# A change to a kernel

A Trainium2 kernel in raw Bass. Each change is traced through the code before it is run; then its result is given, and at the end why.

## The inputs

From the reference program:

~~~python
D_MODEL = 2048
BATCH = 1
SEQ = 256
DEPTH = 1
CHUNK = 64
D_MIX = D_MODEL
D_CONV = D_MIX // 2
D_SSM = D_MIX - D_CONV
CONV_WIDTH = 31
SSM_GROUP = 16
SSM_GROUPS = D_SSM // SSM_GROUP
SSM_STATE = 64
N_MEM = 256
MEM_HEADS = 4
MEM_HEAD_DIM = D_MODEL // MEM_HEADS
PEER_HEADS = 8
PEER_KEYS = 128
PEER_EXPERTS = PEER_KEYS * PEER_KEYS
PEER_DKEY = 128
PEER_HALF = PEER_DKEY // 2
PEER_TOPK = 16
PEER_BLOCK = 128
EPS = 1e-6
F32 = jnp.float32
DEPTH_2 = 2
N_EVEN = (DEPTH_2 + 1) // 2
N_ODD = DEPTH_2 // 2
MEM_LEN = 256
Q_BLOCK = 128
GDN_HEADS = 8
GDN_DK = 128
GDN_DV = 128
GDN_CONV = 5
GDN_CHUNK = 64
GDN_CONV_CH = GDN_HEADS * (2 * GDN_DK + GDN_DV)
DIFF_HEADS = 8
DIFF_DQK = 64
DIFF_DV = 128
SWA_HEADS = 8
SWA_KV_HEADS = 2
SWA_DH = 128
WINDOW = 128
MLA_HEADS = 8
MLA_NOPE = 128
MLA_ROPE = 64
MLA_DV = 128
MLA_KV_RANK = 512
ROPE_BASE = 10000.0
MEM_DH = 128
REL_BUCKETS = 32
REL_MAX_DIST = 128
REL_HEADS = 8
EV_IN = sum(EV_SPLITS)
OD_IN = sum(OD_SPLITS)
F32_2 = jnp.float32
def setup_inputs(seed=0):
    out = dict(first_inputs(seed))
    for name, value in second_inputs(seed + 1).items():
        if name != "x":
            out[name + "_2"] = value
    return out
def setup_inputs(seed=0):
    import zlib
    import numpy as np
    out = dict(_drawn_inputs(seed))
    spreads = {}
    factors = {'conv_ln_b': 3.838,
     'ssm_lam_re': 8.0,
     'norm_mem_g': 7.945,
     'mem_norm_g': 6.363,
     'mem_2': 3.137,
     'ev_norm_2': 7.563,
     'ev_gdn_norm_2': 8.0,
     'ev_diff_qnorm_2': 8.0,
     'ev_diff_knorm_2': 8.0,
     'ev_diff_lambda_2': 8.0,
     'ev_diff_subln_2': 8.0,
     'ev_mem_norm_2': 8.0,
     'ev_mem_w_kv_2': 4.212,
     'ev_mem_qnorm_2': 8.0,
     'ev_mem_knorm_2': 8.0,
     'od_norm_2': 8.0,
     'od_swa_qnorm_2': 8.0,
     'od_swa_knorm_2': 8.0,
     'od_swa_sink_2': 8.0,
     'od_mla_kv_norm_2': 8.0,
     'od_mla_qnorm_2': 8.0,
     'od_mla_knorm_2': 8.0,
     'od_mem_norm_2': 8.0,
     'od_mem_w_kv_2': 4.242,
     'od_mem_qnorm_2': 8.0,
     'od_mem_knorm_2': 8.0}
    for name, (base, spread) in spreads.items():
        noise = np.random.default_rng([zlib.crc32(name.encode()), seed]).standard_normal(out[name].shape)
        drawn = base * np.exp(spread * noise) if base else spread * noise
        out[name] = jnp.asarray(drawn.astype(out[name].dtype))
    for name, factor in factors.items():
        out[name] = (out[name] * factor).astype(out[name].dtype)
    return out
~~~

## The kernel

This version passes the check below. Parts that the changes do not touch are left out, as marked.

~~~python
from contextlib import ExitStack
import concourse.bass as bass
import numpy as np
from concourse import mybir
P = 128
SEQ = 256
TILES = SEQ // P
DM = 2048
DC = DM // P
WIDE = 512
EPS = 1e-6
D_CONV = 1024
# ... lines 13 to 15 left out
PAIRS = 1024 // (2 * GROUP_IN)
HEADS1, HEAD1_DIM = 4, 512
PEER_HEADS, PEER_KEYS, PEER_HALF, TOPK = 8, 128, 64, 16
# ... lines 19 to 25 left out
KV_RANK = 512
# ... lines 27 to 75 left out
class Stage:
# ... lines 77 to 91 left out
    def sem(self, name):
        Stage.spent.append(self.nc.alloc_semaphore(f"{self.name}_{name}"))
        return Stage.spent[-1]
    def sb(self, name, shape, dtype=F32):
        return self.stack.enter_context(self.nc.sbuf_tensor(f"{self.name}_{name}", shape, dtype))
    def ps(self, name, shape):
        return self.stack.enter_context(self.nc.psum_tensor(f"{self.name}_{name}", shape, F32))
# ... lines 99 to 101 left out
    def __init__(self, eng, sem, settled=None):
        self.eng, self.sem, self.settled, self.n, self.turn = eng, sem, settled, 0, 0
# ... lines 104 to 110 left out
        before = self.n
# ... lines 112 to 128 left out
class WeightRing:
    SLOTS = 4
    BLOCKS = 2
    LOOPED = 8
    def __init__(self, nc, stack, jobs):
        self.jobs = jobs
        shape = [P, self.SLOTS, self.BLOCKS, WIDE]
        self.ring = stack.enter_context(nc.sbuf_tensor("weight_ring", shape, F32))
        self.leading, self.trailing = (
            stack.enter_context(nc.sbuf_tensor(f"weights_{x}", shape, F32R)) for x in ("leading", "trailing"))
        self.landed = [stack.enter_context(nc.semaphore(f"weights_landed{s}")) for s in range(self.SLOTS)]
        self.split = stack.enter_context(nc.semaphore("weights_split"))
        self.freed = stack.enter_context(nc.semaphore("weights_freed"))
# ... lines 142 to 146 left out
    def source(self, job, c):
        w = self.jobs[job][1]
        piece = w[c] if isinstance(c, int) else w[bass.ds(c, 1)].rearrange("a p n -> p (a n)")
# ... lines 150 to 160 left out
    def rest(self, sp, job):
# ... lines 162 to 182 left out
        sb = lambda name, shape, dt=F32: stack.enter_context(nc.sbuf_tensor(name, shape, dt))
        self.consts = sb("consts", [P, N_CONSTS])
        self.cols = sb("cols", [P, N_COLS])
# ... lines 186 to 235 left out
def feature_norm(k, src, chunks, gain, dst, fetch=None):
    nc = k.nc
    with Stage(nc, "norm") as s:
        sq, scale, sums = s.sb("sq", [P, chunks, SEQ]), s.sb("scale", [P, SEQ]), s.ps("sums", [P, WIDE])
        squared, summed, inverted, step = (s.sem(n) for n in ("squared", "summed", "inverted", "step"))
# ... lines 241 to 270 left out
        self.nc, self.led = nc, s.sem("led")
# ... lines 272 to 277 left out
    def __init__(self, gain, scale, made=False):
        self.gain, self.scale, self.made = gain, scale, made
def linear(k, ring, src, dst, residual=False, tokens=False, parts=None, norm=None, fetch=None):
# ... lines 281 to 289 left out
    with Stage(nc, f"lin_{name}") as s:
# ... lines 291 to 293 left out
        taken = s.sem("taken")
        splitter = Splitter(nc, s)
        leads = 0 if not split_here else blocks if norm else 1
        if summing:
            sq, sums = s.sb("sq", [P, 2, 2, SEQ]), s.ps("sums", [P, WIDE])
            squared, summed, scaled, step = (s.sem(x) for x in ("squared", "summed", "scaled", "step"))
# ... lines 300 to 302 left out
        def piece(n, c):
            g = n * per + (first + c)
            return g, (first + c if loops else g) % slots
# ... lines 306 to 316 left out
        with s.block() as block:
# ... lines 318 to 324 left out
            def _(pe):
# ... lines 326 to 329 left out
                for n, half in tile_list(pe):
                    pe.wait_ge(taken, n + 1)
                    for c in range(per):
                        g, b = piece(n, c)
                        pe.wait_ge(ring.split, g + 1)
                        for sub in range(TILES if tokens else 4):
                            for j in range(blocks):
                                begin, end = c + j == 0, c == per - 1 and j == blocks - 1
                                feat = parts[:, c * blocks + j]
                                high, low = ring.leading[:, b, j], ring.trailing[:, b, j]
                                here = slice(sub * P, (sub + 1) * P)
                                if tokens:
                                    pairs = ((feat[:, 0, here], high), (feat[:, 1, here], high), (feat[:, 0, here], low))
                                else:
                                    pairs = ((high[:, here], feat[:, 0]), (high[:, here], feat[:, 1]), (low[:, here], feat[:, 0]))
                                    begin = begin and sub % 2 == 0
# ... lines 346 to 380 left out
            def _(dve):
                v = nc.vector
                def take(n, half):
                    dve.wait_ge(ring.freed, n * per + (first + per))
                    if tokens:
                        cols = bass.ds(n * WIDE, WIDE) if not isinstance(n, int) else slice(n * WIDE, (n + 1) * WIDE)
# ... lines 387 to 396 left out
                    elif norm:
# ... lines 398 to 400 left out
                        v.tensor_tensor(out, scale, acc[:, half], ALU.mult).then_inc(taken, 1)
                    else:
                        v.tensor_copy(out, acc[:, half]).then_inc(taken, 1)
# ... lines 404 to 407 left out
                dve.sem_inc(taken, 2)
                if summing:
                    ch = Chain(dve, step)
                for n, half in tile_list(dve):
                    for c in range(per):
                        if first_tile(n) and split_here:
                            here = slice(c * blocks, (c + 1) * blocks)
                            if norm:
                                for j in range(blocks):
                                    at = c * blocks + j
                                    dve.wait_ge(splitter.led, c * (leads + 1) + (j + 1))
# ... lines 419 to 423 left out
                        splitter.on_vector(dve, c * (leads + 1) + leads if first_tile(n) else n * per + (leads * per + c),
                                           ring.ring[:, b], ring.leading[:, b], ring.trailing[:, b]).then_inc(ring.split, 1)
                        if summing and second_tile(n):
                            if c == min(1, per - 1):
                                dve.wait_ge(summed, per)
# ... lines 429 to 434 left out
class LinearBeside:
    def __init__(self, k, ring, s, src, dst, tokens=False):
        self.k, self.ring, self.src, self.dst, self.tokens = k, ring, src, dst, tokens
# ... lines 438 to 447 left out
    def on_tensor(self, pe, n, pieces):
        nc, ring, per = self.k.nc, self.ring, self.per
        for c in pieces:
# ... lines 451 to 454 left out
            for sub in range(TILES if self.tokens else 4):
                for j in range(ring.BLOCKS):
                    feat, weight = self.src[:, c * ring.BLOCKS + j], ring.ring[:, b, j]
                    here = slice(sub * P, (sub + 1) * P)
                    still, moving = (feat[:, here], weight) if self.tokens else (weight[:, here], feat)
                    mm = nc.tensor.matmul(self.acc[:, sub, 0:WIDE if self.tokens else SEQ], still, moving, start=c + j == 0,
                                          stop=c == per - 1 and j == ring.BLOCKS - 1)
            mm.then_inc(ring.freed, 1)
    def on_scalar(self, act, n, pieces):
        nc = self.k.nc
        for c in pieces:
            act.wait_ge(self.ring.freed, self.position(n, c)[0] + 1)
            act.sem_inc(self.ring.split, 1)
            if c == self.per - 1:
# ... lines 469 to 472 left out
                nc.scalar.activation(out, self.acc[:, :, 0:WIDE if self.tokens else SEQ], ACT.Copy).then_inc(self.beside_taken, 1)
def head_norm(k, src, chunks, heads_per_chunk, width, gain, rope=None, here=None, fetch=None):
# ... lines 475 to 477 left out
    with Stage(nc, "hnorm") as s:
        sq, scale = s.sb("sq", [P, chunks, SEQ]), s.sb("scale", [P, n, copies] if copies else [P, n])
        if rope:
            squared_rope, rope_src, rope_out, rope_gain = rope
            pairs = squared_rope.shape[1]
            sq_rope = s.sb("sq_rope", [P, pairs, SEQ])
        sums, row = s.ps("sums", [P, WIDE]), s.ps("row", [P, chunks, SEQ])
        squared, summed, inverted, spread, step = (s.sem(x) for x in ("squared", "summed", "inverted", "spread", "step"))
# ... lines 486 to 488 left out
        with s.block() as block:
            if fetch:
                @block.sync
                def _(sp):
                    for to, found in fetch[1]:
                        sp.dma_start(to[:], found).then_inc(fetch[0], 16)
# ... lines 495 to 504 left out
            def _(pe):
# ... lines 506 to 517 left out
                mm.then_inc(summed, 1)
# ... lines 519 to 530 left out
            def _(dve):
                ch = Chain(dve, step)
                dve.wait_ge(summed, 1)
# ... lines 534 to 560 left out
def to_tokens(k, src, dst, chunks):
    nc = k.nc
    with Stage(nc, "turn") as s:
        turned = s.ps("turned", [P, 4, 4, P])
        made, taken = s.sem("made"), s.sem("taken")
        groups = [(t, c) for t in range(TILES) for c in range(0, chunks, 4)]
        with s.block() as block:
            @block.tensor
            def _(pe):
                for n, (t, c) in enumerate(groups):
                    if n >= 4:
                        pe.wait_ge(taken, n - 3)
# ... lines 573 to 576 left out
            def _(dve):
                for n, (t, c) in enumerate(groups):
                    w = min(4, chunks - c)
                    dve.wait_ge(made, n + 1)
                    nc.vector.tensor_copy(dst[:, t, c * P:(c + w) * P], turned[:, n % 4, 0:w]).then_inc(taken, 1)
def from_tokens_add(k, src, dst):
    nc = k.nc
    with Stage(nc, "back") as s:
        turned = s.ps("turned", [P, 4, 2, SEQ])
        made, taken = s.sem("made"), s.sem("taken")
        with s.block() as block:
            @block.tensor
            def _(pe):
                for n in range(DC // 2):
                    if n >= 4:
                        pe.wait_ge(taken, n - 3)
# ... lines 593 to 599 left out
            def _(dve):
                for n in range(DC // 2):
                    dve.wait_ge(made, n + 1)
                    here = dst[:, 2 * n:2 * n + 2]
                    nc.vector.tensor_tensor(here, here, turned[:, n % 4], ALU.add).then_inc(taken, 1)
def causal_conv(k, ring, proj, out, h, key):
    nc = k.nc
    chunks, pad = D_CONV // P, CONV_WIDTH - 1
    with Stage(nc, "conv") as s:
        mixed = s.sb("mixed", [P, chunks, pad + SEQ])
        sq, scale, mean = s.sb("sq", [P, chunks, SEQ]), s.sb("scale", [P, TILES]), s.sb("mean", [P, SEQ])
# ... lines 611 to 613 left out
        opened, step, summed = s.sem("opened"), s.sem("step"), s.sem("summed")
# ... lines 615 to 618 left out
        with s.block() as block:
# ... lines 620 to 623 left out
            def _(act):
                act.sem_inc(keys.beside_taken, 1)
# ... lines 626 to 634 left out
            def _(dve):
# ... lines 636 to 653 left out
                dve.sem_inc(convolved, 1)
                dve.wait_ge(summed, 1)
# ... lines 656 to 658 left out
                dve.wait_ge(summed, 2)
# ... lines 660 to 669 left out
            def _(pe):
# ... lines 671 to 675 left out
                mm.then_inc(summed, 1)
# ... lines 677 to 681 left out
                mm.then_inc(summed, 1)
# ... lines 683 to 687 left out
def state_space(k, ring, u, out, h, value):
# ... lines 689 to 691 left out
    with Stage(nc, "ssm") as s:
        cols = {n: s.sb(n, [P, PAIRS]) for n in (
# ... lines 694 to 706 left out
        driven, rotated, observed, taken = (s.sem(n) for n in ("driven", "rotated", "observed", "taken"))
# ... lines 708 to 712 left out
        with s.block() as block:
# ... lines 714 to 718 left out
            def _(pool):
                with pool.Fori(0, turns) as i:
                    pool.dma_start(b_in[:], a["ssm_b"][bass.ds(i * P, P)]).then_inc(b_here, 16)
                    pool.wait_ge(driven, i + 1)
                    pool.sem_inc(b_used, 1)
            @block.scalar
            def _(act):
# ... lines 726 to 731 left out
                act.sem_inc(values.beside_taken, 1)
# ... lines 733 to 740 left out
            def _(pe):
                def turn(i, n, m):
# ... lines 743 to 756 left out
                    pe.wait_ge(taken, i + 1)
# ... lines 758 to 761 left out
            def _(dve):
# ... lines 763 to 795 left out
                for i in ch.loop(turns, 19):
# ... lines 797 to 834 left out
                    v.scalar_tensor_tensor(out=o, in0=u[:, bass.ds(i, 1)].rearrange("p a t -> p (a t)"),
                                           scalar=k.col("ssm_d")[:, bass.ds(i, 1)], in1=y[:, 0:SEQ],
                                           op0=ALU.mult, op1=ALU.add).then_inc(taken, 1)
# ... lines 838 to 853 left out
        linear(k, ring, k.x, proj, norm=Norm(k.col("norm_mix_g"), scale), fetch=(mem_here, [(h, k.args["mem_t"])]))
# ... lines 855 to 866 left out
def attention(k, turns, q, kk, v, out, scale, kq=1, dv=1, kind="plain", share=None, bias=None, sink=None,
# ... lines 868 to 873 left out
    with Stage(nc, "attn") as s:
# ... lines 875 to 883 left out
        top, low, total, inv, extra = (s.sb(n, [P, sets, TILES]) for n in ("top", "low", "total", "inv", "extra"))
        score, turned = s.ps("score", [P, sets, TILES, SEQ]), s.ps("turned", [P, heads, TILES, SEQ])
        got = s.ps("got", [P, heads, max(2, dv), SEQ])
        staged, scored, step, maxed, raised, ready = (
            s.sem(n) for n in ("staged", "scored", "step", "maxed", "raised", "ready"))
        transposed, copied, made, taken = (s.sem(n) for n in ("transposed", "copied", "made", "taken"))
# ... lines 890 to 915 left out
        with s.block() as block:
            @block.gpsimd
            def _(pool):
                if not staged_turns:
                    return
                pool.sem_inc(spare, 2)
# ... lines 922 to 932 left out
            def _(pe):
                for i, b in every_turn(pe):
# ... lines 935 to 944 left out
                    for c in range(heads):
                        pe.wait_ge(ready, i * heads + (c + 1))
# ... lines 947 to 959 left out
                    pe.wait_ge(taken, i * heads + heads)
                    if staged_turns:
                        pe.sem_inc(spare, 1)
            @block.scalar
            def _(act):
                for i, _ in every_turn(act):
# ... lines 966 to 976 left out
                    act.wait_ge(taken, i * heads + heads)
            @block.vector
            def _(dve):
# ... lines 980 to 982 left out
                for i in ch.loop(turns, steps):
# ... lines 984 to 999 left out
                    for c in range(sets):
# ... lines 1001 to 1015 left out
                        else:
                            ins.then_inc(ready, 1)
# ... lines 1018 to 1020 left out
                    for c in range(heads):
                        dve.wait_ge(made, i * heads + (c + 1))
                        nc.vector.tensor_copy(out[:, bass.ds((i * heads + c) * dv, dv)], got[:, c, 0:dv]).then_inc(taken, 1)
def cross_attention(k, ring, h, y, key, value):
    with k.nc.sbuf_tensor("ca_scale", [P, SEQ], F32) as scale:
        linear(k, ring, k.x, h, norm=Norm(k.col("norm_mem_g"), scale))
    attention(k, HEADS1 // 2, h, key, value, y, HEAD1_DIM ** -0.5, kq=HEAD1_DIM // P, dv=HEAD1_DIM // P)
    linear(k, ring, y, k.x, residual=True)
# ... lines 1029 to 1035 left out
class MemoryBeside:
    HEADS_OF_LINEAR = 2
    def __init__(self, k, ring, s, mem_here, feats, own, outs, kept):
        self.k, self.ring, self.mem_here, self.feats, self.outs, self.kept = k, ring, mem_here, feats, outs, kept
# ... lines 1040 to 1048 left out
        self.squared, self.summed, self.featured, self.row_made, self.col_made, self.evicted, self.scaled, self.stored = (
            s.sem(f"mem_{x}") for x in ("squared", "summed", "featured", "row_made", "col_made", "evicted", "scaled", "stored"))
    def sq(self, c):
        return self.outs[c // 4][:, c % 4]
    def on_sync(self, sp):
        for m in range(4):
            self.ring.rest(sp, self.first_job + m)
        for m in range(4):
            if m % 2 == 0:
                sp.wait_ge(self.scaled, m // 2 + 1)
# ... lines 1059 to 1075 left out
    def prepare_on_tensor(self, pe):
# ... lines 1077 to 1085 left out
        mm.then_inc(self.summed, 1)
    def prepare_on_vector(self, dve, ch):
        dve.wait_ge(self.summed, 1)
# ... lines 1089 to 1091 left out
    def on_tensor(self, pe, turn):
        nc, ring = self.k.nc, self.ring
# ... lines 1094 to 1099 left out
        for c in range(at * 4, at * 4 + 4):
# ... lines 1101 to 1105 left out
            for sub in range(TILES if tokens else 4):
                for j in range(ring.BLOCKS):
                    feat, weight = self.feats[m // 2][:, c * ring.BLOCKS + j], ring.ring[:, b, j]
                    here = slice(sub * P, (sub + 1) * P)
                    if tokens:
                        out, still, moving, begin = self.acc[:, sub], feat[:, here], weight, True
                    else:
                        out, still, moving, begin = self.acc[:, sub // 2, (sub % 2) * SEQ:(sub % 2 + 1) * SEQ], weight[:, here], feat, sub % 2 == 0
                    mm = nc.tensor.matmul(out, still, moving, start=begin and c + j == 0, stop=c == 7 and j == ring.BLOCKS - 1,
                                          skip_group_check=not tokens)
            mm.then_inc(ring.freed, 1)
    def on_scalar(self, act, turn):
        nc = self.k.nc
        m, at = divmod(turn, self.HEADS_OF_LINEAR)
        for c in range(at * 4, at * 4 + 4):
            act.wait_ge(self.ring.freed, self.first + m * 8 + c + 1)
            act.sem_inc(self.ring.split, 1)
        if at == 1:
            if m % 2 == 0:
                nc.scalar.activation(self.outs[m][:].rearrange("p (a b) t -> p a (b t)", a=2), self.acc[:],
                                     ACT.Copy).then_inc(self.evicted, 1)
            else:
# ... lines 1128 to 1130 left out
                for t in range(TILES):
                    ins = nc.scalar.activation(value[:, t], self.acc[:, t], ACT.Copy, scale=self.col[:, t:t + 1])
                ins.then_inc(self.evicted, 1)
    def finish_on_vector(self, dve):
        for m in (0, 2):
            dve.wait_ge(self.evicted, m + 1)
            self.k.nc.vector.tensor_tensor(self.outs[m][:], self.outs[m][:],
                                           self.row[:].unsqueeze(1).to_broadcast([P, 4, SEQ]),
                                           ALU.mult).then_inc(self.scaled, 1)
def choose_experts(k, ring, query, first, second, weight, memory):
    nc = k.nc
    with Stage(nc, "topk") as s:
# ... lines 1143 to 1145 left out
        score = s.ps("score", [P, 2, 4, PEER_KEYS])
# ... lines 1147 to 1153 left out
        low, total, inv = (s.sb(x, [P, TILES, 1]) for x in ("low", "total", "inv"))
        here, staged, scored, step, lowed, raised = (
            s.sem(n) for n in ("here", "staged", "scored", "step", "lowed", "raised"))
        free, settled, act_settled = s.sem("free"), s.sem("settled"), s.sem("act_settled")
        with s.block() as block:
            @block.scalar
            def _(act):
                act.dma_start(keys[:], k.args["peer_keys"]).then_inc(here, 16)
                beside.prepare_on_scalar(act)
                for i in range(PEER_HEADS):
                    beside.on_scalar(act, i)
                    act.wait_ge(lowed, i + 1)
                    act.sem_inc(act_settled, 1)
                    for t in range(TILES):
                        ins = nc.scalar.activation(raw[:, t], chosen[:, t], ACT.Exp, bias=low[:, t], accum_out=total[:, t])
# ... lines 1169 to 1195 left out
            def _(dve):
# ... lines 1197 to 1202 left out
                def top16(parts):
                    for step_of in (
                        lambda values, rest, top, pos: v.max(top[:, 0:8], values),
                        lambda values, rest, top, pos: v.max_index(pos[:, 0:8], top[:, 0:8], values),
                        lambda values, rest, top, pos: v.match_replace(rest, top[:, 0:8], values, -3e38),
                        lambda values, rest, top, pos: v.max(top[:, 8:16], rest),
                        lambda values, rest, top, pos: v.max_index(pos[:, 8:16], top[:, 8:16], rest),
# ... lines 1210 to 1214 left out
                rows = lambda x: x.unsqueeze(2).to_broadcast(wide)
                cols = lambda x: x.unsqueeze(1).to_broadcast(wide)
                grid = lambda x: x.rearrange("p (a b) -> p a b", a=TOPK)
                all_picks = [P, TILES * TOPK, TOPK]
                count16 = k.const("time")[:, 0:TOPK].unsqueeze(1).to_broadcast(all_picks)
                picks = lambda x: x[:].rearrange("p t j -> p (t j)").unsqueeze(2).to_broadcast(all_picks)
                beside.prepare_on_vector(dve, ch)
                for i in ch.loop(PEER_HEADS, 6 + 1 + 5 + 1 + 3 + 1 + 1 + 1 + 1 + 1):
                    dve.wait_ge(scored, i + 1)
                    ch.then(v.tensor_copy(flat_s[:].rearrange("p (t h) k -> p h t k", h=2), score[:, :, 0:TILES]))
                    dve.sem_inc(free, 1)
# ... lines 1226 to 1228 left out
                    both(lambda t: v.tensor_tensor(grid(sums[:, t]), rows(best[:, t, 0]), cols(best[:, t, 1]), ALU.add))
                    top16([(sums[:, t], sums_left[:, t], chosen[:, t], at[:, t]) for t in range(TILES)])
                    v.tensor_scalar(low[:], chosen[:, :, 0:1], -1.0, None, ALU.mult)
                    ch.then(v.tensor_copy(col[:], at[:]))
                    dve.sem_inc(lowed, 1)
# ... lines 1234 to 1240 left out
                    for t in range(TILES):
                        mine = slice(t * TOPK, (t + 1) * TOPK)
                        v.tensor_tensor(hit_a[:, mine], hit_a[:, mine], cols(wheref[:, t, 0]), ALU.mult)
                        ins = v.tensor_tensor(hit_b[:, mine], hit_b[:, mine], cols(wheref[:, t, 1]), ALU.mult)
# ... lines 1245 to 1253 left out
def write_gates(k, first, second, weight, gates):
    nc = k.nc
    blocks, side = SEQ // 32, 8
    with Stage(nc, "gates") as s:
        turned = s.ps("turned", [P, 2, WIDE])
        laid = s.ps("laid", [P, 6, WIDE])
# ... lines 1260 to 1267 left out
        with s.block() as block:
            @block.tensor
            def _(pe):
                for n, x in enumerate((first, second, weight)):
# ... lines 1272 to 1288 left out
            def _(dve):
                v = nc.vector
                for n, x in enumerate((first_t, second_t, weight_t)):
# ... lines 1292 to 1294 left out
                dve.sem_inc(made, 4)
                with dve.Fori(0, turns // 2) as i:
                    for b in range(2):
# ... lines 1298 to 1303 left out
                        v.tensor_tensor(one_first[:, b], numbers.unsqueeze(1).to_broadcast([P, side, P]),
                                        first_t[:, bass.ds(tok, side)].unsqueeze(2).to_broadcast([P, side, P]),
                                        ALU.is_equal).then_inc(made_first, 1)
            @block.scalar
            def _(act):
                act.sem_inc(laid_out, 4)
                with act.Fori(0, blocks // 2) as i:
                    for b in range(2):
                        act.wait_ge(written, i * 2 + (b + 1))
                        for q in range(8):
                            act.wait_ge(made, i * 16 + (8 * b + q + 5))
                            ins = nc.scalar.activation(
                                staging[:, b, :, 4 * q:4 * q + 4].rearrange("p g t n -> p t g n"),
                                laid[:, q % 4].rearrange("p (t g n) -> p t g n", t=4, g=8), ACT.Copy)
                            ins.then_inc(laid_out, 1)
            @block.sync
            def _(sp):
                sp.sem_inc(written, 2)
                with sp.Fori(0, blocks // 2) as i:
                    for b in range(2):
                        sp.wait_ge(laid_out, i * 16 + (8 * b + 12))
                        sp.dma_start(gates[:, :, bass.ds(i * 64 + 32 * b, 32)].rearrange("g p t n -> p g (t n)"),
                                     staging[:, b].rearrange("p g t n -> p g (t n)")).then_inc(stored[b], 16)
                        sp.wait_ge(stored[b], i * 16 + 16)
                        sp.sem_inc(written, 1)
def dense_experts(k, ring, parts, scale, gates, out):
    nc = k.nc
    job = ring.at
    ring.at += 1
# ... lines 1333 to 1345 stand in the diff
        with s.block() as block:
            @block.sync
            def _(sp):
                ring.rest(sp, job)
            @block.gpsimd
            def _(pool):
                nc.gpsimd.memset(out, 0.0).then_inc(cleared, 1)
                pool.sem_inc(gate_used, 8)
                with pool.Fori(0, groups) as g:
                    pool.wait_ge(gate_used, g * 8 + 8)
                    pool.dma_start(gate[:].rearrange("p t n -> p (t n)"),
                                   gates[bass.ds(g, 1)].rearrange("g p t n -> p (g t n)")).then_inc(gate_here, 16)
            @block.tensor
            def _(pe):
                with pe.Fori(0, groups) as g:
                    for n in range(4):
                        for c in range(8):
                            at, b = piece(g, n * 8 + c)
# ... lines 1364 to 1379 stand in the diff
                    for n in range(4):
                        bank = n % 2
                        for c in range(8):
                            at, b = piece(g, half + n * 8 + c)
                            pe.wait_ge(ring.split, at + 1)
                            if c == 0:
                                pe.wait_ge(taken, g * 4 + (n + 1))
                            if n == 0:
                                pe.wait_ge(ready, g * 8 + (c + 1))
                            for t in range(TILES):
                                toks = slice(t * P, (t + 1) * P)
                                for j in range(blocks):
                                    i2 = c * blocks + j
                                    begin, end = i2 == 0, i2 == TOPK - 1
                                    pairs = ((act_parts[:, i2, 0, toks], ring.leading[:, b, j]),
                                             (act_parts[:, i2, 1, toks], ring.leading[:, b, j]),
                                             (act_parts[:, i2, 0, toks], ring.trailing[:, b, j]))
                                    for m, (still, moving) in enumerate(pairs):
                                        mm = nc.tensor.matmul(down[:, bank, t], still, moving, start=begin and m == 0,
                                                              stop=end and m == 2)
                            mm.then_inc(ring.freed, 1)
            @block.scalar
            def _(act):
                def lead(g, j):
                    at, b = piece(g, j)
# ... lines 1405 to 1420 stand in the diff
                        to = act_parts[:, 4 * n + 2 * q:4 * n + 2 * q + 2, 0]
                        nc.scalar.activation(to, act_out[:, q], ACT.Copy).then_inc(led, 1)
                with act.Fori(0, groups) as g:
                    for j in range(per):
# ... lines 1425 to 1433 stand in the diff
                v = nc.vector
                def trail(g, j):
                    at, b = piece(g, j)
# ... lines 1437 to 1450 stand in the diff
                    for q in range(2):
                        at = 4 * n + 2 * q
                        dve.wait_ge(curved, g * 8 + (2 * n + q + 1))
                        v.tensor_tensor(act_out[:, q], act_in[:, q], gate[:, :, at:at + 2].rearrange("p t n -> p n t"),
                                        ALU.mult).then_inc(gated, 1)
                    for q in range(2):
                        at = 4 * n + 2 * q
                        dve.wait_ge(led, g * 8 + (2 * n + q + 1))
                        v.tensor_tensor(act_parts[:, at:at + 2, 1], act_out[:, q], act_parts[:, at:at + 2, 0].bitcast(F32),
                                        ALU.subtract).then_inc(ready, 1)
                        dve.sem_inc(gate_used, 1)
                def take(g, n):
                    here = out[:, :, n * WIDE:(n + 1) * WIDE]
                    dve.wait_ge(ring.freed, piece(g, half + n * 8 + 7)[0] + 1)
                    v.tensor_tensor(here, here, down[:, n % 2], ALU.add).then_inc(taken, 1)
# ... lines 1466 to 1480 stand in the diff
                            take(g - 1, 3)
                        if n >= 5 and c == 4:
                            take(g, n - 5)
                take(groups - 1, 3)
def experts(k, ring, h):
    nc = k.nc
    k.memory = nc.dram_tensor("memory_rows", (4, P, 4 * SEQ), F32, kind="Internal").ap()
    gates = nc.dram_tensor("expert_gates", (8, P, SEQ, TOPK), F32, kind="Internal").ap()
    with ExitStack() as st:
        sb = lambda n, shape, dt=F32: st.enter_context(nc.sbuf_tensor(n, shape, dt))
        out = h[:].rearrange("p (t c) f -> p t (c f)", t=TILES)
        parts, scale = sb("pe_parts", [P, DC, 2, SEQ], F32R), sb("pe_scale", [P, SEQ])
        with ExitStack() as inner:
            sb = lambda n, shape, dt=F32: inner.enter_context(nc.sbuf_tensor(n, shape, dt))
            query, first, second, weight = sb("pe_query", [P, 8, SEQ]), *(
                sb(f"pe_{x}", [P, TILES, PICKS]) for x in ("first", "second", "weight"))
            with ExitStack() as early:
                sb = lambda n, shape: early.enter_context(nc.sbuf_tensor(n, shape, F32))
                memory = [sb(f"mem_{x}", [P, 4, SEQ]) for x in ("k2", "v2", "k3", "v3")]
                mem, mem_here = sb("pe_mem", [P, DC, SEQ]), early.enter_context(nc.semaphore("pe_mem_here"))
                linear(k, ring, k.x, query, parts=parts, norm=Norm(k.col("norm_ffn_g"), scale),
                       fetch=(mem_here, [(mem, k.args["mem2_t"])]))
                choose_experts(k, ring, query, first, second, weight, (mem_here, (h, mem), mem, memory, k.memory))
            write_gates(k, first, second, weight, gates)
        dense_experts(k, ring, parts, scale, gates, out)
        from_tokens_add(k, out, k.x)
def narrow(k, name, x, norm, out, width, twice):
    nc = k.nc
    with Stage(nc, "narrow") as s:
        w = s.sb("w", [P, DC, 2 * width if twice else width])
        got = s.ps("got", [P, WIDE])
        here, made, weighed = s.sem("here"), s.sem("made"), s.sem("weighed")
        if not twice:
            turned, upright, col = s.ps("turned", [P, TILES, P]), s.sem("upright"), s.sb("col", [P, TILES])
        with s.block() as block:
# ... lines 1516 to 1535 left out
            def _(dve):
                dve.wait_ge(here, 32 if twice else 16)
                nc.vector.tensor_tensor(w[:], w[:], norm.gain.unsqueeze(2).to_broadcast([P, DC, w.shape[2]]),
# ... lines 1539 to 1548 left out
def write_bias_rows(k, scratch):
    nc = k.nc
    with Stage(nc, "bias") as s:
        table, rows, got = s.sb("table", [BUCKETS, 8]), s.sb("rows", [8, WIDE]), s.ps("got", [8, WIDE])
        here, made, taken, stored = s.sem("here"), s.sem("made"), s.sem("taken"), s.sem("stored")
        with s.block() as block:
            @block.sync
            def _(sp):
                sp.dma_start(table[:], k.args["rel_bias"]).then_inc(here, 16)
                sp.wait_ge(taken, 1)
# ... lines 1559 to 1565 left out
            def _(dve):
                dve.wait_ge(made, 1)
                nc.vector.tensor_copy(rows[:], got[:]).then_inc(taken, 1)
def load_bias(k, scratch, bias, band, falling):
    nc = k.nc
    half = 4 * SPAN
    with Stage(nc, "bias_in") as s:
        turned = s.ps("turned", [P, 3, WIDE])
        here, made, taken = s.sem("here"), s.sem("made"), s.sem("taken")
        source = bass.AP(tensor=scratch.tensor, offset=0, ap=[[1, P], [WIDE, 8], [1, SPAN]])
        with s.block() as block:
# ... lines 1577 to 1580 left out
            def _(pe):
                pe.wait_ge(here, 16)
                for n in range(2):
                    if n:
                        pe.wait_ge(taken, n)
                    for m in range(3):
                        at = n * half + m * WIDE
                        mm = nc.tensor.matmul(turned[:, m], k.const("flip"), falling[:, at:at + WIDE], start=True, stop=True)
                    mm.then_inc(made, 1)
            @block.vector
            def _(dve):
                for n in range(2):
# ... lines 1593 to 1596 left out
                    if band:
                        ins = nc.vector.tensor_tensor(here_out, k.const("band").unsqueeze(1).to_broadcast([P, 4, SPAN]), got,
# ... lines 1599 to 1601 left out
                    ins.then_inc(taken, 1)
def centered_conv(k, x):
    nc = k.nc
    chunks, pad, side = 24, (GDN_CONV - 1) // 2, 4
    with Stage(nc, "conv5") as s:
# ... lines 1607 to 1609 left out
        with s.block() as block:
# ... lines 1611 to 1623 left out
            def _(dve):
                ch = Chain(dve, step)
                for i in ch.loop(chunks // side, GDN_CONV):
# ... lines 1627 to 1638 left out
                    dve.sem_inc(done, 1)
def delta_gates(k, ba, beta, log_decay):
    nc = k.nc
    n = 2 * GDN_HEADS
    with Stage(nc, "gates") as s:
        a, mag, pos, rate = (s.sb(x, [P, TILES, n]) for x in ("a", "mag", "pos", "rate"))
        step, based, grown, exped, rated = (s.sem(x) for x in ("step", "based", "grown", "exped", "rated"))
        both = lambda x: x.unsqueeze(1).to_broadcast([P, TILES, n])
        with s.block() as block:
            @block.vector
            def _(dve):
# ... lines 1650 to 1655 left out
                dve.sem_inc(based, 1)
# ... lines 1657 to 1670 left out
def delta_chunk(k, direction, t, first, q, kk, k_tok, v_tok, beta, log_decay, state, out, spare):
    nc = k.nc
    H = GDN_HEADS
    cols = slice(direction * H, direction * H + H)
# ... lines 1675 to 1678 left out
    upto, before = k.const("upto")[:, half], k.const("before")[:, half]
    mask_at = CONST_AT["levels"][0] + direction * LEVELS * P
    with Stage(nc, "delta") as s:
# ... lines 1682 to 1685 left out
        ps_a, ps_b, ps_c, ps_g = s.ps("ps_a", wide), s.ps("ps_b", wide), s.ps("ps_c", wide), s.ps("ps_g", [P, WIDE])
        step, summed, shifted, decayed, based, scores, queried = (
            s.sem(n) for n in ("step", "summed", "shifted", "decayed", "based", "scores", "queried"))
# ... lines 1689 to 1691 left out
        rowed, kk_taken, ready = s.sem("rowed"), s.sem("kk_taken"), s.sem("ready")
# ... lines 1693 to 1696 left out
        over_heads = lambda m: m.unsqueeze(1).to_broadcast(wide)
        over_width = lambda m: m.unsqueeze(2).to_broadcast(wide)
        with s.block() as block:
            @block.tensor
            def _(pe):
# ... lines 1702 to 1705 left out
                mm.then_inc(summed, 1)
# ... lines 1707 to 1717 left out
                pe.wait_ge(ready, 1)
# ... lines 1719 to 1755 left out
            def _(act):
                act.wait_ge(summed, 1)
# ... lines 1758 to 1762 left out
                with act.Fori(0, LEVELS) as i:
                    for g in range(2):
                        act.wait_ge(joined, i * 2 + (g + 1))
                        nc.scalar.activation(group(z, g), group(ps_a, g), ACT.Copy).then_inc(zed, 1)
            @block.vector
            def _(dve):
# ... lines 1769 to 1771 left out
                dve.wait_ge(summed, 1)
# ... lines 1773 to 1777 left out
                dve.sem_inc(shifted, 1)
# ... lines 1779 to 1785 left out
                dve.sem_inc(kk_taken, 1)
# ... lines 1787 to 1791 left out
                dve.sem_inc(ready, 1)
# ... lines 1793 to 1817 left out
                dve.sem_inc(level_in, 1)
# ... lines 1819 to 1834 left out
        sb = lambda n, shape: st.enter_context(nc.sbuf_tensor(n, shape, F32))
# ... lines 1836 to 1848 left out
def difference_weight(k, out, subln):
    nc = k.nc
    with Stage(nc, "lambda") as s:
        prod, dots = s.sb("prod", [P, 2, 64]), s.sb("dots", [P, 2])
        step, ready, raised = s.sem("step"), s.sem("ready"), s.sem("raised")
        lam = k.row("lam").rearrange("p (a b d) -> p a b d", a=2, b=2)
        with s.block() as block:
            @block.vector
            def _(dve):
# ... lines 1858 to 1860 left out
                v.tensor_reduce(dots[:], prod[:], AX.X, ALU.add).then_inc(ready, 1)
# ... lines 1862 to 1866 left out
            def _(act):
                act.wait_ge(ready, 1)
# ... lines 1869 to 1872 left out
def even_layer(k, ring):
# ... lines 1874 to 1876 left out
    with ExitStack() as st:
        sb = lambda n, shape: st.enter_context(nc.sbuf_tensor(n, shape, F32))
        y, ba, scale = sb("ev_y", [P, 20, SEQ]), sb("ev_ba", [P, TILES, 32]), sb("ev_scale", [P, SEQ])
        inner = st.enter_context(ExitStack())
        features = ExitStack()
        parts = features.enter_context(nc.sbuf_tensor("ev_parts", [P, DC, 2, SEQ], F32R, side="right"))
# ... lines 1883 to 1908 left out
        linear(k, ring, k.x, proj, parts=parts, norm=norm)
# ... lines 1910 to 1915 left out
        linear(k, ring, y, k.x, residual=True)
# ... lines 1917 to 1973 left out
def odd_layer(k, ring):
    nc = k.nc
    with ExitStack() as st:
        sb = lambda n, shape: st.enter_context(nc.sbuf_tensor(n, shape, F32))
# ... lines 1978 to 1992 left out
        with ExitStack() as part:
# ... lines 1994 to 1996 left out
            with nc.sbuf_tensor("la_parts", [P, 4, 2, SEQ], F32R) as parts, nc.sbuf_tensor("la_scale", [P, SEQ], F32) as scale:
# ... lines 1998 to 2018 left out
        linear(k, ring, y, k.x, residual=True)
# ... lines 2020 to 2022 left out
        ring = WeightRing(nc, stack, [(name, a[f"w_{name}"], tiles, per) for name, tiles, per in JOBS])
# ... lines 2024 to 2094 left out
def device_inputs(x):
# ... lines 2096 to 2100 left out
    cols = {
# ... lines 2102 to 2146 left out
    up = one["od_mla_w_kv_up_2"].reshape(KV_RANK, 8, 2 * dk)
# ... lines 2148 to 2183 left out
~~~

## The check

Each version is built for the chip and then run in the instruction-level simulator with its race detector on. The run must end, and the outputs must be finite and agree with the reference within bounds. A version can fail by a data race, a semaphore race, a deadlock, NaN or inf, wrong values, a read of memory that it has not written, or a refusal by the build. The simulator fills memory that was never written with NaN and refuses most reads of bytes that still belong to an earlier tile.

## Change 1, to the kernel above

~~~diff
--- before.py
+++ after.py
@@ -1333,13 +1333,13 @@
     _, _, groups, per = ring.jobs[job]
     base, blocks, slots, half = ring.first[job], ring.BLOCKS, ring.SLOTS, per // 2
     with Stage(nc, "dense") as s:
-        up, down = s.ps("up", [P, 4, WIDE]), s.ps("down", [P, 2, TILES, WIDE])
+        up, down = s.ps("up", [P, 2, 4, SEQ]), s.ps("down", [P, 2, TILES, WIDE])
         gate = s.sb("gate", [P, SEQ, TOPK])
-        low, act_in, act_out = (s.sb(x, [P, 2, 2, SEQ]) for x in ("low", "act_in", "act_out"))
+        act_in, act_out = (s.sb(x, [P, 2, 2, SEQ]) for x in ("act_in", "act_out"))
         act_parts = s.sb("act_parts", [P, TOPK, 2, SEQ], F32R)
-        gate_used, upped, lowed, added, summed, curved, gated, led, ready, emptied, taken, cleared = (
-            s.sem(x) for x in ("gate_used", "upped", "lowed", "added", "summed", "curved", "gated", "led", "ready", "emptied",
-                               "taken", "cleared"))
+        gate_used, upped, scaled, curved, gated, led, ready, emptied, taken, cleared = (
+            s.sem(x) for x in ("gate_used", "upped", "scaled", "curved", "gated", "led", "ready", "emptied", "taken",
+                               "cleared"))
         gate_here, split_led = s.sem("gate_here"), s.sem("split_led")
         def piece(g, j):
             return g * per + (base + j), (base + j) % slots
@@ -1364,16 +1364,17 @@
                             pe.wait_ge(ring.split, at + 1)
                             for sub in range(4):
                                 if c == 0 and sub % 2 == 0:
-                                    pe.wait_ge(summed, g * 8 + (2 * n + sub // 2 + 1))
+                                    pe.wait_ge(scaled, g * 8 + (2 * n + sub // 2 + 1))
                                 for j in range(blocks):
                                     feat = parts[:, c * blocks + j]
                                     cols = slice(sub * P, (sub + 1) * P)
                                     begin, end = c + j == 0, c == 7 and j == blocks - 1
-                                    high = (ring.leading[:, b, j, cols], feat.rearrange("p a t -> p (a t)"), up[:, sub])
-                                    rest = (ring.trailing[:, b, j, cols], feat[:, 0], up[:, sub, 0:SEQ])
-                                    pairs = (rest, high) if end else (high, rest)
-                                    for m, (still, moving, to) in enumerate(pairs):
-                                        mm = nc.tensor.matmul(to, still, moving, start=begin and m == 0, stop=end and m == 1)
+                                    pairs = ((ring.leading[:, b, j, cols], feat[:, 0]), (ring.leading[:, b, j, cols], feat[:, 1]),
+                                             (ring.trailing[:, b, j, cols], feat[:, 0]))
+                                    for m, (still, moving) in enumerate(pairs):
+                                        mm = nc.tensor.matmul(up[:, n % 2, sub], still, moving,
+                                                              start=begin and m == 0 and sub % 2 == 0,
+                                                              stop=end and m == 2, skip_group_check=True)
                                 if c == 7 and sub == 1:
                                     mm.then_inc(upped, 1)
                             mm.then_inc(ring.freed, 1)
@@ -1405,16 +1406,9 @@
                     act.wait_ge(ring.landed[b], ring.landings(g, per, base + j))
                     act.wait_ge(ring.freed, at - slots + 1)
                     nc.scalar.activation(ring.leading[:, b], ring.ring[:, b], ACT.Copy).then_inc(split_led, 1)
-                def lower(g, n):
-                    for q in range(2):
-                        if q == 0:
-                            act.wait_ge(upped, g * 4 + (n + 1))
-                        else:
-                            act.wait_ge(ring.freed, piece(g, n * 8 + 7)[0] + 1)
-                        nc.scalar.activation(low[:, q], up[:, 2 * q:2 * q + 2, SEQ:], ACT.Copy).then_inc(lowed, 1)
                 def curve(g, n):
                     for q in range(2):
-                        act.wait_ge(summed, g * 8 + (2 * n + q + 3))
+                        act.wait_ge(scaled, g * 8 + (2 * n + q + 5))
                         nc.scalar.activation(act_in[:, q], act_in[:, q], ACT.Gelu_apprx_tanh).then_inc(curved, 1)
                     for q in range(2):
                         act.wait_ge(gated, g * 8 + (2 * n + q + 1))
@@ -1425,9 +1419,7 @@
                         lead(g, j)
                         n, c = divmod(j, 8)
                         if 1 <= n <= 4:
-                            if c == 2:
-                                lower(g, n - 1)
-                            if c == 4:
+                            if c == 3:
                                 curve(g, n - 1)
             @block.vector
             def _(dve):
@@ -1437,14 +1429,14 @@
                     dve.wait_ge(split_led, g * per + (j + 1))
                     v.tensor_tensor(ring.trailing[:, b], ring.ring[:, b], ring.leading[:, b].bitcast(F32),
                                     ALU.subtract).then_inc(ring.split, 1)
-                def add(g, n):
+                def scale_sums(g, n):
                     for q in range(2):
-                        dve.wait_ge(lowed, g * 8 + (2 * n + q + 1))
-                        v.tensor_tensor(act_in[:, q], low[:, q], up[:, 2 * q:2 * q + 2, 0:SEQ], ALU.add).then_inc(added, 1)
-                    for q in range(2):
-                        dve.wait_ge(added, g * 8 + (2 * n + q + 1))
-                        v.tensor_tensor(act_in[:, q], act_in[:, q], scale[:].unsqueeze(1).to_broadcast([P, 2, SEQ]),
-                                        ALU.mult).then_inc(summed, 1)
+                        if q == 0:
+                            dve.wait_ge(upped, g * 4 + (n + 1))
+                        else:
+                            dve.wait_ge(ring.freed, piece(g, n * 8 + 7)[0] + 1)
+                        v.tensor_tensor(act_in[:, q], scale[:].unsqueeze(1).to_broadcast([P, 2, SEQ]),
+                                        up[:, n % 2, 2 * q:2 * q + 2], ALU.mult).then_inc(scaled, 1)
                 def weigh(g, n):
                     if n == 0:
                         dve.wait_ge(gate_here, g * 16 + 16)
@@ -1466,15 +1458,15 @@
                 dve.wait_ge(cleared, 1)
                 v.memset(down[:, 1], 0.0).then_inc(emptied, 1)
                 dve.wait_ge(emptied, 1)
-                dve.sem_inc(summed, 2)
+                dve.sem_inc(scaled, 4)
                 dve.sem_inc(taken, 1)
                 with dve.Fori(0, groups) as g:
                     for j in range(per):
                         trail(g, j)
                         n, c = divmod(j, 8)
                         if 1 <= n <= 4:
-                            if c == 2:
-                                add(g, n - 1)
+                            if c == 1:
+                                scale_sums(g, n - 1)
                             if c == 4:
                                 weigh(g, n - 1)
                         if n == 0 and c == 4:
~~~

### Trace

1. Hunks in order.
- Hunk 1: PSUM `up` becomes `[P, 2, 4, SEQ]`; SBUF `low` goes; semaphores `lowed`, `added` and `summed` go, `scaled` comes.
- Hunk 2 (PE): the wait moves to `scaled`. Three 256-column matmuls per block go to `up[:, n % 2, sub]`, with start only on even `sub`, and `skip_group_check=True`.
- Hunk 3 (ACT): `lower` goes; `curve` waits `scaled` at `2 * n + q + 5`.
- Hunk 4 (ACT): `curve` is called at `c == 3` where it was called at `c == 4`.
- Hunk 5 (DVE): `add` becomes `scale_sums`, one multiply per `q`, from PSUM `up` to `act_in`.
- Hunk 6 (DVE): the opening credit is `scaled` 4; `scale_sums` is called at `c == 1`; `weigh` stays at `c == 4`.

2. PSUM space and banks. `up` is 2 x 4 x 256 x 4 = 8192 bytes per partition, four banks. `down` is 2 x 2 x 512 x 4 = 8192 bytes, four banks. The sum is 16 KiB, the same as before. Each `up[:, n % 2, sub]` is 1 KiB, so subs 0 and 1 share one bank and subs 2 and 3 the next. A 256-column fp32 output stays inside one bank. SBUF use falls because `low` is gone.

3. Does sub 0's start destroy sub 1's sum? `start=begin and m == 0 and sub % 2 == 0` fires at c = 0, j = 0, m = 0 for subs 0 and 2. The Trainium skill's PSUM page says such a matmul clears the written bits of the whole bank on the quadrants written, and that a later matmul without the flag overwrites where the bit is clear. Sub 1 starts after sub 0's work on c = 0, so its first matmul overwrites its own columns 256 to 511 and later ones add. No start falls in the bank again until n + 2. The three products are high x feat 0, high x feat 1 and low x feat 0, which are the terms the old two-half sum had. The sums are right.

4. Can PE overwrite a bank that DVE has yet to read? PE waits `g * 8 + (2 * n + sub // 2 + 1)`. With the credit of 4, n = 0 needs 1 and 2, and n = 1 needs 3 and 4, so both pass at g = 0. For n = 2, q = 0 the wait is 5, which is the credit plus `scale_sums(0, 0)` q = 0. For n = 3, q = 1 it is 8, which is the fourth scaling. At g = 1, n = 0 it is 9, which needs five scalings, so (0, 2) q = 0 is done. Each is the previous user of that bank, so the count is exact.

5. Are the operands of `scale_sums` legal and written? Inputs are SBUF `scale` broadcast to [P, 2, SEQ] and PSUM `up[:, n % 2, 2 * q:2 * q + 2]`; only one comes from PSUM, and the output is SBUF. For q = 0 the wait is `upped`, attached to sub 1's last matmul at c = 7. For q = 1 it is `ring.freed` for piece `n * 8 + 7`, attached to sub 3's last matmul. While q = 0 is read PE writes subs 2 and 3 in another bank. This closes.

6. Is `act_in` safe? `curve` waits credit 4 plus 2n + q + 1 scalings, so each GELU follows its own write. The next `scale_sums` follows `weigh` of the previous n, whose waits on `led` come after ACT's wait on `gated`, which the readers of `act_in` raised. So the earlier reads have ended before the overwrite.

7. Now the moved call. ACT's loop does `lead(g, j)` and then, at `c == 3`, `curve(g, n - 1)`. Within `curve`, after both GELUs raise `curved`, comes `act.wait_ge(gated, g * 8 + (2 * n + q + 1))`. Who raises `gated`, and what must that engine pass first?

8. `gated` is raised only by `weigh`, in `v.tensor_tensor(act_out[:, q], ...).then_inc(gated, 1)`. No opening credit goes to it: DVE's opening `sem_inc` lines touch only `scaled` and `taken`. DVE calls `weigh(g, n - 1)` at `c == 4`, after `trail(g, j)` of that same j. `trail` begins with `dve.wait_ge(split_led, g * per + (j + 1))`.

9. Run g = 0. At j = 9 DVE does `trail(0, 9)` and `scale_sums(0, 0)`; PE can finish piece 7 because pieces up to 7 have been split, so `scaled` reaches 6. ACT does leads 8 to 11, each waiting for piece j - 4 to be freed, which PE supplies. At j = 11, n = 1, c = 3, ACT has raised `split_led` to 12 and enters `curve(0, 0)`. Its waits for `scaled` 5 and 6 are met, both GELUs run, `curved` reaches 2, and ACT then waits for `gated` >= 1.

10. DVE at j = 10 and 11 does `trail` only, with waits of 11 and 12, both met. At j = 12 `trail(0, 12)` waits for `split_led` >= 13. The thirteenth increment is `lead(0, 12)`, which stands on ACT after `curve(0, 0)`. ACT's stream is blocked at its wait on `gated`. `weigh(0, 0)`, which would raise it, stands on DVE after `trail(0, 12)`.

11. Could another increment break the cycle? `split_led` is raised only in `lead`; ACT's body, DVE's body, PE's body, the pool and sync blocks are printed and none raises it elsewhere. PE uses up the pieces already split, through piece 11, and then waits on `ring.split` for piece 12, which the blocked `trail` would raise. Before the change `curve` came at c = 4, after `lead(0, 12)`, so DVE could pass `trail(0, 12)` and reach `weigh`. Moving `curve` one place earlier without moving `weigh` closes the cycle.

12. Other places, briefly: `take` and the down half keep their counts, and `weigh` keeps its own waits. Nothing earlier in the stage fails by steps 2 to 6.

13. Weighing: the PSUM sharing and the new counts hold. The cycle between ACT's wait for `gated` 1 and DVE's wait for `split_led` 13 is met in the first group on every schedule, before any output is made. The forecast is a deadlock in `dense_experts`.

Verdict before the run: it deadlocks (chance of passing: 2 in 100).

### Result

The version deadlocked.

~~~text
DeadlockException: Deadlock detected!
simulate(): machine quiescent with 42 timeline(s) still parked — deadlock:
  core 0 I-10359: parked on SemWait { wait: SyncWait { sync_type: semaphore, id: 104, ant_name: Some("weights_split"), wait_mode: sem_ge_imm, wait_value: Some(277), wait_reg: None }, receive_overhead_ns: 0 }
  core 0 I-11544: parked on SemWait { wait: SyncWait { sync_type: semaphore, id: 104, ant_name: Some("weights_split"), wait_mode: sem_ge_reg, wait_value: None, wait_reg: Some("PE_tmp_11541") }, receive_overhead_ns: 29 }
~~~

## Trying a fix

Step 10 found this fault. The second line is PE's: `PE_tmp_11541` on `weights_split`. The first line's 277 names no engine. A repair can let `weigh` run before `trail` needs the next lead; calling it at `c == 3` keeps the earlier `curve`.

~~~diff
--- before.py
+++ after.py
@@ -1468,5 +1468,5 @@
                             if c == 1:
                                 scale_sums(g, n - 1)
-                            if c == 4:
+                            if c == 3:
                                 weigh(g, n - 1)
                         if n == 0 and c == 4:
~~~

At j = 11 `trail` needs `split_led` 12, which ACT raises before entering `curve`. `weigh(0, 0)` then follows and supplies `gated`, so ACT reaches `lead(0, 12)`. The order of `scale_sums`, `weigh` and the next `scale_sums` is unchanged, and so are all counts. The remaining risk is a race or bank fault in the shared `up` that the deadlock hid; the bank and credit steps 3 to 5 make that unlikely. Chance of passing: 90 in 100.

The patched version passed the check.

The run confirms that `weigh` at `c == 3` lets the stage end with right values in the simulator (not run on a chip). The patch cures the fault: `trail` for the next piece now follows `weigh`. It keeps the whole change and gives up only the old place of that `trail`, ahead of DVE's waits on `curved` and `led`. No other printed place needs mending.

## Why change 1 failed

A wait may stand only where the partner can raise its count without anything that follows the wait. The rule comes from the code, with the PSUM page's statement that ScalarE and VectorE queues are strict FIFO. Before the change `curve` and `weigh` stood at the same `c`, each behind its own engine's `lead` or `trail` of the same piece, so the `lead` that this `trail` waits for came before ACT's wait on `gated`. A chip would hang on the same cycle (not run).

The trace in hindsight. The forecast was right, and steps 8 to 10 decided it. Recounting agrees: `scaled` is 4 + 2 = 6 against waits of 5 and 6, and `trail(0, 12)` waits for 13. Step 11 correctly finds the only source of `split_led` in printed lines. The patched version keeps the bank sharing, the credit of 4 and the direct multiply from PSUM of steps 2 to 6, so its pass settles those in the simulator only. No second fault showed.

To carry over. When a call is moved within one engine's loop, compare its place with the partner engine's call in the same trip: a wait placed before the increment that lets the partner reach its answer closes a cycle.
